# A change to a kernel

A Trainium2 kernel in raw Bass. Each change is traced through the code before it is run; then its result is given, and at the end why.

## The inputs

From the reference program:

~~~python
D_MODEL = 1024
BATCH = 1
SEQ = 256
DEPTH = 2
CTX_LEN = 256
GRID_W = 64
N_MOD = 6
CONV_DIM = 512
CONV_K = 31
MLA_HEADS = 8
Q_LORA = 384
KV_LORA = 256
QK_NOPE = 64
QK_ROPE = 32
V_HEAD = 64
QK_HEAD = QK_NOPE + QK_ROPE
AXIS_PAIRS = QK_ROPE // 4
ROPE_THETA = 10000.0
SOFTMAX_SCALE = 1.0 / math.sqrt(QK_HEAD)
Q_BLOCK = 128
GMLP_DIM = 512
GMLP_GROUPS = 8
GMLP_GROUP_DIM = GMLP_DIM // GMLP_GROUPS
CHUNK = 128
N_BRANCH = 3
COL_Q = 2 * CONV_DIM
COL_KV = COL_Q + Q_LORA
COL_KR = COL_KV + KV_LORA
COL_GM = COL_KR + QK_ROPE
COL_GATE = COL_GM + 2 * GMLP_DIM
IN_DIM = COL_GATE + N_BRANCH * D_MODEL
D_FF = 2816
N_EXPERTS = 8
TOP_K = 2
D_FF_EXPERT = 3584
MOE_BLOCK = 128
N_DENSE_LAYERS = (DEPTH + 1) // 2
N_MOE_LAYERS = DEPTH // 2
RMS_EPS = 1e-6
LN_EPS = 1e-5
kernel_name = "hybrid_conv_mla_gmlp_moe_dit"
~~~

The reference program's inputs, by name, type and shape:

~~~text
x: float32 [1, 256, 1024]
c: float32 [1, 1024]
ctx: float32 [1, 256, 1024]
c_ctx: float32 [1024]
w_mod: float32 [2, 1024, 6144]
b_mod: float32 [2, 6144]
norm_g: float32 [2, 4, 1024]
w_in: float32 [2, 1024, 5792]
b_gate: float32 [2, 3072]
conv_dw: float32 [2, 31, 512]
conv_db: float32 [2, 512]
conv_ln_g: float32 [2, 512]
conv_ln_b: float32 [2, 512]
w_conv_out: float32 [2, 512, 1024]
q_norm_g: float32 [2, 384]
w_uq: float32 [2, 384, 768]
kv_norm_g: float32 [2, 256]
w_ukv: float32 [2, 256, 1024]
w_attn_out: float32 [2, 512, 1024]
gmlp_ln_g: float32 [2, 512]
gmlp_ln_b: float32 [2, 512]
w_spatial: float32 [2, 8, 128, 128]
b_spatial: float32 [2, 8, 128]
w_gmlp_out: float32 [2, 512, 1024]
w_out: float32 [2, 1024, 1024]
ffn_w13: float32 [1, 1024, 5632]
ffn_w2: float32 [1, 2816, 1024]
router_w: float32 [1, 1024, 8]
moe_w13: float32 [1, 8, 1024, 7168]
moe_w2: float32 [1, 8, 3584, 1024]
~~~

## The kernel

This version passes the check below. Parts that the changes do not touch are left out, as marked.

~~~python
from contextlib import ExitStack
import numpy as np
import concourse.bass as bass
from concourse import mybir
F32 = mybir.dt.float32
F32R = mybir.dt.float32r
I32 = mybir.dt.int32
U32 = mybir.dt.uint32
ACT = mybir.ActivationFunctionType
ALU = mybir.AluOpType
AX = mybir.AxisListType
P = 128
D = 1024
KD = D // P
LAT = 256
TOK = 512
LAYERS = 2
HEADS = 8
QK_HEAD = 96
NOPE = 64
VH = 64
# ... lines 22 to 35 left out
TAPS_UNIT = (2, 3)
# ... lines 37 to 49 left out
HN = FFE // NB
# ... lines 51 to 69 left out
ESPLIT = 6
BLOCKS_MIN, BLOCKS_MAX = 4, 11
BLOCKS = BLOCKS_MAX + 1
VECS = 6
# ... lines 74 to 77 left out
MOD_COL = 256
def plan():
    chunks, accs = [], []
    for L in range(LAYERS):
        for t in ("kv0", "kv1", "kr", "q0", "q1", "q2"):
            chunks.append((t, L))
            accs.append((t, L))
        for i in range(4):
            for s in ("cg", "ca"):
                chunks.append((s, L, i))
                accs.append((s, L, i))
        chunks.append(("uk", L))
        accs += [("uk", L, j) for j in range(4)]
        chunks.append(("uv", L))
        accs += [("uv", L, t) for t in range(4)]
# ... lines 93 to 98 stand in the diff
                accs.append((s, L, i))
        for f in range(8):
            for key, fed in [(("gate", L, f, b), [("gate", L, f, b)]) for b in range(3)] + [
                    (("br", L, f), [("br", L, f, 0), ("br", L, f, 1)]), (("brg", L, f), [("br", L, f, 2)])]:
                chunks.append(key)
                accs += fed
        for f in range(8):
            chunks.append(("out", L, f))
            accs.append(("out", L, f))
# ... lines 108 to 122 left out
CHUNK, ACC, PART = plan()
# ... lines 124 to 130 left out
    def next(self, s, k=1):
        self.n[s] = self.n.get(s, 0) + k
        return self.n[s]
def build(nc, A, out):
    with ExitStack() as ctx:
        at = [16512]
        def place(name, shape, dt, where=None):
            size = 4 * int(np.prod(shape[1:]))
            if where is None:
                where = at[0]
                at[0] += (size + 31) // 32 * 32
            return nc.alloc_sbuf_tensor_at(name, shape, dt, offset=where)
        def sem(name):
            return ctx.enter_context(nc.semaphore(name))
        hres = place("hres", [P, KD, TOK], F32)
        par = [place(f"par{L}", [P, NPAR], F32) for L in range(LAYERS)]
        ident = place("ident", [P, P], F32)
        ones = place("ones", [P, P], F32)
        rope = place("rope", [P, LAT], F32)
# ... lines 150 to 153 left out
        rstd = place("rstd", [P, TOK], F32)
        rdiag = rstd[:, 0:2 * P].rearrange("p (t q) -> p t q", t=2)
        std_at = at[0]
        std = place("std", [P, TOK], F32)
        rcol = place("rcol", [P, 2], F32)
        fin_sq = place("fin_sq", [P, 2], F32)
        wsT_at = at[0]
        wsT = place("wsT", [P, 8, P], F32)
# ... lines 162 to 168 stand in the diff
        cs32 = place("cs32", [P, KD, 2], F32, at[0] + 1024)
        modrow = [place(f"modrow{i}", [P, 256], F32) for i in range(2)]
        base = at[0]
        raw = [place(f"raw{i}", [P, CH], F32) for i in range(RAW)]
        whi = [place(f"whi{i}", [P, CH], F32R) for i in range(SPLIT)]
        wlo = [place(f"wlo{i}", [P, CH], F32R) for i in range(SPLIT)]
        ah = place("ah", [P, KD, TOK], F32R)
# ... lines 176 to 180 left out
        oh = place("oh", [P, 4, TOK], F32R)
        ol = place("ol", [P, 4, TOK], F32R)
# ... lines 183 to 186 left out
        cnh = place("cnh", [P, 5, TOK], F32R)
        cnl = place("cnl", [P, 5, TOK], F32R)
# ... lines 189 to 193 left out
        UPW = 4 * 2 * (LAT + 2 * PAD) * 4
        up = place("up", [P, 4, 2, LAT + 2 * PAD], F32, w0)
        w1 = w0 + (UPW + 31) // 32 * 32
        mod_a = [place(f"mod_a{i}", [P, CH], F32, w) for i, w in enumerate((u0, u0 + 4096, w1 + 37888))]
        c32 = place("c32", [P, 5, TOK], F32, w1)
        sq5 = place("sq5", [P, 5, TOK], F32, w1 + 10240)
        csig = place("csig", [P, 2, TOK], F32, w1 + 20480)
        krt = place("krt", [P, 2, TOK], F32, w1 + 24576)
        kT = place("kT", [QK_HEAD, HEADS, TOK], F32, w1)
        V = place("V", [P, 4, HEADS * VH], F32, w1 + 16384)
# ... lines 204 to 210 stand in the diff
        sq4 = place("sq4", [P, 4, TOK], F32, w1 + 24576)
        mh = place("mh", [P, KD, TOK], F32R, w0)
        ml = place("ml", [P, KD, TOK], F32R, w0 + 16384)
        gsig = place("gsig", [P, 3, TOK], F32, w1 + 32768)
        msum = place("msum", [P, 2, TOK], F32, gm0 + 16384)
        y16 = place("y16", [P, KD, TOK], F32, u0)
        ysq = place("ysq", [P, 2, TOK], F32, u0 + 16384)
# ... lines 218 to 246 left out
        before = [place(f"before{i}", [P, 16], F32) for i in range(2)]
# ... lines 248 to 267 left out
        def ftok(t, k, nk=1):
            return hres[:, k:k + nk, LAT + t * P:LAT + (t + 1) * P]
        ps = [ctx.enter_context(nc.psum_tensor(f"bank{i}", [P, 512], F32)) for i in range(8)]
        acc_bank = ps[0:2]
        STAT, MISC = ps[2], ps[3]
        sc_bank = ps[4:6]
        TB = ps[6]
        o_bank = (ps[7], ps[3])
        const_landed = sem("const_landed")
# ... lines 277 to 283 left out
        chunk_used = sem("chunk_used")
        part = sem("part")
        acc_free = [sem("acc_free0"), sem("acc_free1")]
# ... lines 287 to 302 left out
        rdiag_ready = sem("rdiag_ready")
        norm_t = sem("norm_t")
        x_hi = sem("x_hi")
        x_lo = sem("x_lo")
        sub_ready = sem("sub_ready")
        sig_ready = sem("sig_ready")
        sc_ready = sem("sc_ready")
# ... lines 310 to 320 stand in the diff
        sp_psum = sem("sp_psum")
        sp_done = sem("sp_done")
        res_ready = sem("res_ready")
        tap_done = [sem(f"tap_done{i}") for i in range(4)]
        conv_sum = sem("conv_sum")
        raw_e = [sem(f"raw_e{i}") for i in range(ERAW)]
        e_hi = sem("e_hi")
# ... lines 328 to 356 left out
        def p_(L, name, i=0, n=1):
            c = PCOL[name] + i
            return par[L][:, c:c + n]
        def streams(n):
            return [(0, LAT, 0)] + ([(LAT, TOK, 1)] if n == TOK else [])
        def live(L):
            return TOK if L < LAYERS - 1 else LAT
        def mod_bank(v):
            return (STAT if 2 <= v < VECS else sc_bank[v % 2])[:, 0:256]
        def column_bank(v):
# ... lines 367 to 372 stand in the diff
            a = ACC[key]
            eng.wait_ge(acc_free[a % 2], a // 2 + 1)
        n_const = 2
        block = ctx.enter_context(nc.Block())
        @block.sync
        def _(sp):
            sp.dma_start(cs32[:], A["cvec"]).then_inc(c_landed, 16)
            sp.dma_start(sel8[:], A["sel8"]).then_inc(c_landed, 16)
            sp.dma_start(hres[:], A["xT"]).then_inc(xt_landed, 16)
            sp.dma_start(ones[:], A["ones"]).then_inc(ones_landed, 16)
            for i in range(MOD_START):
                sp.dma_start(mod_s[i][:], A["mod"][i]).then_inc(mods_landed[i], 16)
                if i == KD:
                    for L in range(LAYERS):
                        sp.dma_start(par[L][:], A["par"][L]).then_inc(par_landed, 16)
            total = len(CHUNK)
            for c in range(total):
                if c >= RAW:
                    sp.wait_ge(w_lo, c - RAW + 1)
                sp.dma_start(raw[c % RAW][:], A["dense"][c]).then_inc(raw_landed[c % RAW], 16)
                if c == RAW - 1:
# ... lines 394 to 402 stand in the diff
            sp.dma_start(iota[:], A["iota"]).then_inc(const_landed, 16)
            sp.dma_start(U[:], A["upper"]).then_inc(const_landed, 16)
            sp.dma_start(rw[:], A["rw"]).then_inc(const_landed, 16)
            sp.wait_ge(niter_ready, 1)
            n_iter = sp.value_load(niter_i[0:1, 0:1], min_val=BLOCKS_MIN, max_val=BLOCKS_MAX)
            first = sp.value_load(ids_i[0:1, 0:1], min_val=0, max_val=EXPERTS - 1)
            def fetch(expert, c, place_):
                sp.dma_start(eraw[place_ % ERAW][:], A["moe"][bass.ds(expert, 1), c].rearrange("a p n -> (a p) n")
                             ).then_inc(raw_e[place_ % ERAW], 16)
            for i in range(EPRE + ERAW):
                if i >= ERAW:
                    sp.wait_ge(e_lo, i - ERAW + 1)
                fetch(first, stored(i + (EFIRST if i < EPRE else -EPRE)), i)
            with sp.Fori(0, n_iter) as it:
                this = sp.value_load(ids_i[0:1, bass.ds(it, 1)], min_val=0, max_val=EXPERTS - 1)
                following = sp.value_load(ids_i[0:1, bass.ds(it + 1, 1)], min_val=0, max_val=EXPERTS - 1)
                for c in range(EN):
                    sp.wait_ge(e_lo, it * EN + (EPRE + c + 1))
# ... lines 421 to 423 left out
            sp.wait_ge(e_lo, n_iter * EN + (EPRE + ERAW))
            for half in range(2):
                sp.wait_ge(fin_ready, KD // 2 * (half + 1))
                ks = slice(KD // 2 * half, KD // 2 * (half + 1))
                sp.dma_start(out[:, ks, :], hres[:, ks, 0:LAT]).then_inc(out_landed, 16)
            sp.wait_ge(out_landed, 32)
        @block.gpsimd
        def _(pool):
# ... lines 432 to 434 left out
            pool.wait_ge(chunk_used, CHUNK[("brg", 0, 7)] + 1)
            for i in range(VECS * KD):
                if i == MOD_B - 1:
                    pool.wait_ge(chunk_used, CHUNK[("out", 0, 0)] + 1)
# ... lines 439 to 442 left out
        def _(pe):
            n = Counts()
            def mm3(dst, wh, wl, xh, xl, first, last):
                pe.matmul(dst, wh, xh, start=first, stop=False, skip_group_check=True)
                pe.matmul(dst, wh, xl, start=False, stop=False, skip_group_check=True)
                return pe.matmul(dst, wl, xh, start=False, stop=last, skip_group_check=True)
            def weights(key):
                c = CHUNK[key]
                pe.wait_ge(w_lo, c + 1)
                return whi[c % SPLIT], wlo[c % SPLIT]
            def bank(key):
                a = ACC[key]
                if a >= 2:
                    pe.wait_ge(acc_free[a % 2], a // 2)
                return acc_bank[a % 2]
            def column_tile(key, xh, xl, nk, ntok, off=0, acc=None, wait_x=None, signal=chunk_used):
                wh, wl = weights(key)
                b = bank(acc or key)
                for k in range(nk):
                    if wait_x is not None:
                        pe.wait_ge(x_lo, wait_x[k])
                    cols = slice(off + k * P, off + (k + 1) * P)
# ... lines 465 to 507 left out
            for L in range(LAYERS):
# ... lines 509 to 518 left out
                else:
# ... lines 520 to 522 left out
                    for k in range(KD):
                        pe.wait_ge(sq_ready, n.next(sq_ready))
                        mm = pe.matmul(STAT[:], ones[:], t16[:, k, :], start=(k == 0), stop=(k == KD - 1),
                                       skip_group_check=True)
# ... lines 527 to 547 left out
                wh, wl = weights(("uk", L))
                for j in range(4):
                    b = bank(("uk", L, j))
                    for k in range(2):
                        cols = slice(k * 512 + j * P, k * 512 + (j + 1) * P)
                        mm = mm3(b[:], wh[:, cols], wl[:, cols], cnh[:, k, :], cnl[:, k, :], k == 0, k == 1)
                    mm.then_inc(chunk_used if j == 3 else part, 1)
                wh, wl = weights(("uv", L))
                for t in range(4):
                    b = bank(("uv", L, t))
                    ts = slice(t * P, (t + 1) * P)
                    for k in range(2):
                        mm = mm3(b[:], cnh[:, k, ts], cnl[:, k, ts], wh[:, k * 512:(k + 1) * 512],
                                 wl[:, k * 512:(k + 1) * 512], k == 0, k == 1)
                    mm.then_inc(chunk_used if t == 3 else part, 1)
# ... lines 563 to 594 stand in the diff
                    lo, hi = keys_of(t)
                    nk = (hi - lo) // P
                    pe.wait_ge(pt_ready, base_u + u + 1)
# ... lines 598 to 622 stand in the diff
                    column_tile(("gu", L, i), ah, al, KD, nq)
                    if i == 0:
                        stat_bank()
                        if L == 0:
                            pe.wait_ge(mod_taken, 2)
                        taken(pe, ("gv", L, 3))
                        for k in range(4):
                            mm = pe.matmul(STAT[:, 0:nq], ones[:], vT[:, k, 0:nq], start=(k == 0), stop=(k == 3))
# ... lines 631 to 648 left out
                for i in range(4):
                    if L or i >= 2:
                        pe.wait_ge(sp_done, 4 * L + i - 1)
# ... lines 652 to 670 left out
                for f in range(8):
# ... lines 672 to 674 left out
                    if f >= 1:
                        pe.wait_ge(sq_ready, n.next(sq_ready))
                        pe.matmul(STAT[:, 0:nq], ones[:], ysq[:, (f - 1) % 2, 0:nq], start=(f == 1), stop=False,
                                  skip_group_check=True).then_inc(ysq_used, 1)
                pe.wait_ge(sq_ready, n.next(sq_ready))
                pe.matmul(STAT[:, 0:nq], ones[:], ysq[:, 1, 0:nq], start=False, stop=True,
                          skip_group_check=True).then_inc(sumsq_psum, 1)
                n.next(sumsq_psum)
                if L == 0:
# ... lines 684 to 686 left out
                    for k in range(KD):
                        pe.wait_ge(sq_ready, n.next(sq_ready))
                        mm = pe.matmul(STAT[:], ones[:], t16[:, k, :], start=(k == 0), stop=(k == KD - 1),
                                       skip_group_check=True)
# ... lines 691 to 698 left out
                if L == 0:
# ... lines 700 to 702 left out
                    for g, ng in enumerate(FF_GROUPS):
# ... lines 704 to 712 left out
                        for f in range(8):
# ... lines 714 to 716 left out
                            if g == 2 and f >= 1:
                                pe.wait_ge(sq_ready, n.next(sq_ready))
                                pe.matmul(STAT[:], ones[:], fh[:, (f - 1) % 2, :], start=(f == 1), stop=False,
                                          skip_group_check=True).then_inc(ysq_used, 1)
                        k0 += ng
                    pe.wait_ge(sq_ready, n.next(sq_ready))
                    pe.matmul(STAT[:], ones[:], fh[:, 1, :], start=False, stop=True,
                              skip_group_check=True).then_inc(sumsq_psum, 1)
# ... lines 725 to 745 left out
            pe.matmul(STAT[:, 16:24], ones[:], mask[:, 1, :], start=False, stop=True,
                      skip_group_check=True).then_inc(rank_psum, 1)
# ... lines 748 to 827 left out
            for pair in range(4):
                for i in range(2):
                    k = 2 * pair + i
                    for t in range(2):
                        mm = pe.matmul(ps[4 + pair][:, i * LAT + t * P:i * LAT + (t + 1) * P],
                                       macc[:, t, k * P:(k + 1) * P], rdiag[:, t, :], start=True, stop=True,
                                       skip_group_check=True)
                mm.then_inc(mt_psum, 1)
        @block.scalar
        def _(act):
# ... lines 838 to 847 left out
            def chain(ins):
                ins.then_inc(act_chain, 1)
                act.wait_ge(act_chain, n.next(act_chain))
            def await_acc(key, chunk=None):
# ... lines 852 to 854 left out
            def await_part(key, chunk):
# ... lines 856 to 858 left out
            def root(ntok, inv_n, which):
                act.wait_ge(sumsq_psum, n.next(sumsq_psum))
                nc.scalar.activation(std[:, 0:ntok], STAT[:, 0:ntok], ACT.Sqrt, bias=eps[:, which:which + 1],
                                     scale=inv_n).then_inc(std_ready, 1)
# ... lines 863 to 873 left out
            def copy_rows(v):
# ... lines 875 to 877 left out
                nc.scalar.copy(modrow[v % 2][:], mod_bank(v)).then_inc(mod_rows, 1)
# ... lines 879 to 881 left out
            for L in range(LAYERS):
# ... lines 883 to 899 left out
                def low_rank(t, name, ntok):
                    b, free = await_acc((name, L))
                    nc.scalar.copy(c32[:, t, 0:ntok], b[:, 0:ntok]).then_inc(free, 1)
                    act.wait_ge(free, ACC[(name, L)] // 2 + 1)
# ... lines 904 to 906 left out
                b, free = await_acc(("kr", L))
                nc.scalar.copy(krt[64:96, 0, LAT:TOK], b[64:96, LAT:TOK]).then_inc(sig_ready, 1)
                for t in range(3):
                    low_rank(2 + t, f"q{t}", nq)
                def low_norm(tiles, ntok, g_name):
                    for t in tiles:
                        act.wait_ge(norm_t, n.next(norm_t))
                        nc.scalar.copy(cnh[:, t, 0:ntok], sq5[:, t, 0:ntok]).then_inc(x_hi, 1)
                for i in range(4):
                    b, free = await_acc(("cg", L, i))
                    if i >= 2:
                        taken(act, ("ca", L, i - 2))
                    nc.scalar.activation(csig[:, i % 2, 0:nq], b[:, 0:nq], ACT.Sigmoid).then_inc(free, 1)
# ... lines 920 to 928 left out
                for j in range(4):
                    key = ("uk", L, j)
                    b, free = await_part(key, ("uk", L)) if j < 3 else await_acc(key, ("uk", L))
                    chain(nc.scalar.copy(kT[0:64, 2 * j, :], b[0:64, :]))
                    nc.scalar.copy(kT[0:64, 2 * j + 1, :], b[64:128, :]).then_inc(free, 1)
                taken(act, ("kr", L))
                chain(nc.scalar.copy(kT[64:96, :, :], krt[64:96, 0:1, :].broadcast_to([32, HEADS, TOK])))
                for t in range(4):
                    key = ("uv", L, t)
                    b, free = await_part(key, ("uv", L)) if t < 3 else await_acc(key, ("uv", L))
                    nc.scalar.copy(V[:, t, :], b[:]).then_inc(free, 1)
                units = UNITS[L]
# ... lines 941 to 958 stand in the diff
                        act.wait_ge(pt_psum, base_u + u + 1)
# ... lines 960 to 972 stand in the diff
                        if base_u + s >= 2:
                            act.wait_ge(pt_psum, base_u + s - 1)
# ... lines 975 to 986 stand in the diff
                for i in range(4):
                    b, free = await_acc(("gu", L, i))
                    nc.scalar.activation(uT[:, i, 0:nq], b[:, 0:nq], ACT.Gelu_apprx_tanh).then_inc(free, 1)
                    if i == 0:
                        for k in range(4):
                            act.wait_ge(sub_ready, n.next(sub_ready))
                            nc.scalar.activation(sq4[:, k, 0:nq], vT[:, k, 0:nq], ACT.Square).then_inc(sq_ready, 1)
                    if i == 1:
                        root(nq, 1.0 / CONV, 1)
                    if i == 2:
                        for k in range(4):
                            act.wait_ge(norm_t, n.next(norm_t))
                            nc.scalar.activation(vT[:, k, 0:nq], vT[:, k, 0:nq], ACT.Identity,
                                                 bias=p_(L, "gmlp_ln_b", k),
                                                 scale=p_(L, "gmlp_ln_g", k)).then_inc(vt_ready, 1)
                round_to(CHUNK[("gu", L, 3)] + 2)
                for c in range(nq // P):
                    act.wait_ge(vt_psum, n.next(vt_psum))
                    nc.scalar.copy(vtok[:, c, :], TB[:]).then_inc(vtok_ready, 1)
# ... lines 1006 to 1008 left out
                for i in range(4):
                    act.wait_ge(sp_done, 4 * L + i + 1)
                    nc.scalar.copy(gmh[:, i, 0:nq], uT[:, i, 0:nq]).then_inc(x_hi, 1)
                for f in range(8):
                    for b_ in range(3):
                        b, free = await_acc(("gate", L, f, b_))
                        nc.scalar.activation(gsig[:, b_, 0:nq], b[:, 0:nq], ACT.Sigmoid,
                                             bias=p_(L, "b_gate", 8 * b_ + f)).then_inc(free, 1)
                        if (f, b_) == (0, 0):
                            root(nq, 1.0 / CONV, 1)
                        if (f, b_) == (0, 1):
                            for i in range(4):
                                act.wait_ge(norm_t, n.next(norm_t))
                                nc.scalar.activation(vT[:, i, 0:nq], cacc[:, i, 0:nq], ACT.Silu,
                                                     bias=p_(L, "conv_ln_b", i),
                                                     scale=p_(L, "conv_ln_g", i)).then_inc(vt_ready, 1)
                                act.wait_ge(vt_ready, 8 * L + 4 + i + 1)
                                nc.scalar.copy(uch[:, i, 0:nq], vT[:, i, 0:nq]).then_inc(x_hi, 1)
                    round_to(CHUNK[("brg", L, f)] + 2)
                    act.wait_ge(norm_t, n.next(norm_t))
                    nc.scalar.copy(mh[:, f, 0:nq], msum[:, f % 2, 0:nq]).then_inc(x_hi, 1)
                for f in range(8):
                    b, free = await_acc(("out", L, f))
                    nc.scalar.copy(y16[:, f, 0:nq], b[:, 0:nq]).then_inc(free, 1)
                    act.wait_ge(free, ACC[("out", L, f)] // 2 + 1)
# ... lines 1034 to 1042 left out
                if L == 0:
# ... lines 1044 to 1047 left out
                    for g, ng in enumerate(FF_GROUPS):
                        for i in range(ng):
                            k = k0 + i
                            b, free = await_acc(("fa", k))
# ... lines 1052 to 1059 left out
                        for f in range(8):
                            b, free = await_acc(("f2", g, f))
# ... lines 1062 to 1141 left out
        def _(dve):
# ... lines 1143 to 1152 left out
            def chain(ins):
                ins.then_inc(dve_chain, 1)
                dve.wait_ge(dve_chain, n.next(dve_chain))
# ... lines 1156 to 1198 left out
            def taps(count):
                for _ in range(count):
                    if not taps_left:
                        return
                    L, i, t = min(taps_left[:2], key=lambda x: (x[2], x[1]))
                    taps_left.remove([L, i, t])
                    if t + 1 < TAPS:
                        taps_left.insert(0, [L, i, t + 1])
                    ns = live(L) // LAT
                    src = up[:, i, 0:ns, t:t + LAT]
                    acc = cacc[:, i, 0:ns * LAT].rearrange("p (s t) -> p s t", s=ns)
                    w = p_(L, "conv_dw", TAPS * i + t)
                    if t == 0:
                        ins = dve.tensor_scalar(acc, src, w, p_(L, "conv_db", i), ALU.mult, ALU.add)
                    else:
                        dve.wait_ge(tap_done[i], (TAPS - 1) * L + t)
                        ins = dve.scalar_tensor_tensor(acc, src, w, acc, ALU.mult, ALU.add)
                    ins.then_inc(tap_done[i] if t < TAPS - 1 else conv_sum, 1)
            def modulation(L, lo, hi):
                dve.wait_ge(modcol_done, VECS * L + hi // 8)
                cols = column_bank(VECS * L + lo // 8)[:, MOD_COL:MOD_COL + 96].rearrange("p (m s) -> p s m", s=2)
# ... lines 1220 to 1224 left out
                for s in range(2):
                    for w in range(2):
                        scale, gate = slice(24 * w + 8, 24 * w + 16), slice(24 * w + 16, 24 * w + 24)
# ... lines 1228 to 1236 left out
            for L in range(LAYERS):
# ... lines 1238 to 1250 left out
                b, free = await_acc(("kr", L))
                if L == 0:
                    dve.wait_ge(const_landed, 16 * n_const)
                dve.wait_ge(sig_ready, n.next(sig_ready))
                chain(dve.tensor_tensor(krt[64:96, 1, 0:LAT], b[96:128, 0:LAT], rope[96:128, :], ALU.mult))
                chain(dve.tensor_tensor(krt[64:96, 0, 0:LAT], b[64:96, 0:LAT], rope[64:96, :], ALU.mult))
                dve.tensor_tensor(krt[64:96, 0, 0:LAT], krt[64:96, 0, 0:LAT], krt[64:96, 1, 0:LAT],
                                  ALU.add).then_inc(free, 1)
                for t in range(3):
                    rest_to(CHUNK[(f"q{t}", L)] + 2)
                def low_norm(tiles, ntok, name):
                    invert(ntok)
                    for i, t in enumerate(tiles):
                        dve.scalar_tensor_tensor(sq5[:, t, 0:ntok], c32[:, t, 0:ntok], p_(L, name, i),
                                                 rstd[:, 0:ntok], ALU.mult, ALU.mult).then_inc(norm_t, 1)
# ... lines 1266 to 1268 left out
                for i in range(4):
                    rest_to(CHUNK[("cg", L, i)] + 2)
                    b, free = await_acc(("ca", L, i))
                    taken(dve, ("cg", L, i))
                    ns = nq // LAT
                    dve.tensor_tensor(up[:, i, 0:ns, PAD:PAD + LAT],
                                      b[:, 0:nq].rearrange("p (s t) -> p s t", s=ns),
                                      csig[:, i % 2, 0:nq].rearrange("p (s t) -> p s t", s=ns),
                                      ALU.mult).then_inc(free, 1)
                    taken(dve, ("ca", L, i))
                    taps_left.append([L, i, 0])
                    taps(TAPS_CA[i])
                    if i == 1:
                        low_norm((0, 1), TOK, "kv_norm_g")
                    if i == 2:
                        low_norm((2, 3, 4), nq, "q_norm_g")
                rest_to(CHUNK[("uk", L)] + 2)
# ... lines 1286 to 1311 stand in the diff
                        dve.wait_ge(sc_ready, base_u + s + 1)
# ... lines 1313 to 1327 stand in the diff
                    rest_to(CHUNK[("gv", L, i)] + 2)
                    taps(TAPS_GV)
                def centre(x):
                    chain(dve.tensor_scalar(rstd[:, 0:nq], STAT[:, 0:nq], 1.0 / CONV, None, ALU.mult))
                    for i in range(4):
                        dve.tensor_tensor(x[:, i, 0:nq], x[:, i, 0:nq], rstd[:, 0:nq], ALU.subtract).then_inc(sub_ready, 1)
                    dve.wait_ge(sub_ready, n.next(sub_ready, 4))
                rest_to(CHUNK[("gu", L, 0)] + 2)
                taps(TAPS_GV)
                dve.wait_ge(mean_psum, 2 * L + 1)
                centre(vT)
                rest_to(CHUNK[("gu", L, 1)] + 2)
                taps(TAPS_GV)
                invert(nq)
                for i in range(4):
                    dve.tensor_tensor(vT[:, i, 0:nq], vT[:, i, 0:nq], rstd[:, 0:nq], ALU.mult).then_inc(norm_t, 1)
# ... lines 1344 to 1350 left out
                for i in range(4):
# ... lines 1352 to 1357 left out
                    dve.tensor_tensor(uT[:, i, 0:nq], uT[:, i, 0:nq], msum[:, i % 2, 0:nq], ALU.mult).then_inc(sp_done, 1)
                    dve.wait_ge(sp_done, 4 * L + i + 1)
# ... lines 1360 to 1362 left out
                for i in range(4):
                    dve.tensor_tensor(cacc[:, i, 0:nq], cacc[:, i, 0:nq], rstd[:, 0:nq], ALU.mult).then_inc(norm_t, 1)
# ... lines 1365 to 1367 left out
                for f in range(8):
# ... lines 1369 to 1371 left out
                    for b_ in range(3):
                        key = ("br", L, f, b_)
                        b, free = (await_part(key, ("br", L, f)) if b_ == 0 else
                                   await_acc(key, (("br", L, f) if b_ == 1 else ("brg", L, f))))
                        if b_ == 0:
                            for gb in range(3):
                                taken(dve, ("gate", L, f, gb))
                            dve.tensor_tensor(m0, b[:, 0:nq], gsig[:, 0, 0:nq], ALU.mult).then_inc(free, 1)
                        else:
                            dve.tensor_tensor(gsig[:, b_, 0:nq], b[:, 0:nq], gsig[:, b_, 0:nq],
                                              ALU.mult).then_inc(free, 1)
                        dve.wait_ge(free, ACC[key] // 2 + 1)
                    chain(dve.tensor_tensor(m0, m0, gsig[:, 1, 0:nq], ALU.add))
                    dve.tensor_tensor(m0, m0, gsig[:, 2, 0:nq], ALU.add).then_inc(norm_t, 1)
# ... lines 1386 to 1391 left out
                if L == 0:
# ... lines 1393 to 1395 left out
                    for g, ng in enumerate(FF_GROUPS):
                        for i in range(ng):
                            k = k0 + i
                            rest_to(CHUNK[("fa", k)] + 2)
                            b, free = await_acc(("fg", k))
# ... lines 1401 to 1404 left out
                        for f in range(8):
                            b, free = await_acc(("f2", g, f))
# ... lines 1407 to 1563 left out
    kind, L = key[0], key[1]
# ... lines 1565 to 1645 left out
~~~

## The check

Each version is built for the chip and then run in the instruction-level simulator with its race detector on. The run must end, and the outputs must be finite and agree with the reference within bounds. A version can fail by a data race, a semaphore race, a deadlock, NaN or inf, wrong values, a read of memory that it has not written, or a refusal by the build. The simulator fills memory that was never written with NaN and refuses most reads of bytes that still belong to an earlier tile.

## Change 1, to the kernel above

~~~diff
--- before.py
+++ after.py
@@ -93,6 +93,9 @@
         for j in range(4):
             chunks.append(("uq", L, j))
             accs += [("uq", L, j, h) for h in range(2)]
+            if j:
+                accs.append(("ot", L, j - 1))
+        accs.append(("ot", L, 3))
         for s in ("gv", "gu"):
             for i in range(4):
                 chunks.append((s, L, i))
@@ -162,7 +165,7 @@
         bsp = place("bsp", [P, 4, P], F32)
         negmax = place("negmax", [P, 2], F32)
         rsum = place("rsum", [P, 2], F32)
-        rinv = place("rinv", [P, 2], F32)
+        rinv = place("rinv", [P, 4], F32)
         rowmax = place("rowmax", [P, 2], F32)
         moe_base = at[0]
         cst = place("cst", [P, KD, 32], F32)
@@ -204,7 +207,8 @@
         qT = place("qT", [QK_HEAD, 2, TOK], F32, w1 + 24576)
         pr = place("pr", [P, 2, TOK], F32, w1 + 28672)
         pT = place("pT", [P, 2, TOK], F32, w1 + 32768)
-        diag = place("diag", [P, 2, P], F32, w1 + 36864)
+        qT2 = place("qT2", [QK_HEAD, 2, TOK], F32, wsT_at)
+        otok = place("otok", [P, 4, P], F32, std_at)
         uT = place("uT", [P, 4, TOK], F32, w1)
         vT = place("vT", [P, 4, TOK], F32, w1 + 8192)
         vtok = place("vtok", [P, 4, CONV], F32, w1 + 16384)
@@ -310,11 +314,11 @@
         negmax_ready = sem("negmax_ready")
         exp_ready = sem("exp_ready")
         rinv_ready = sem("rinv_ready")
-        p_ready = sem("p_ready")
         pt_psum = sem("pt_psum")
         pt_ready = sem("pt_ready")
         o_psum = sem("o_psum")
         o_ready = sem("o_ready")
+        ot_psum = sem("ot_psum")
         vt_ready = sem("vt_ready")
         vt_psum = sem("vt_psum")
         vtok_ready = sem("vtok_ready")
@@ -367,6 +371,18 @@
             return STAT if 2 <= v < VECS else MISC
         UNITS = {L: [(j, h, t) for j in range(4) for h in range(2) for t in range(live(L) // P)]
                  for L in range(LAYERS)}
+        def pair_units(L):
+            return len(UNITS[L]) // 4
+        def query_pair(L, s):
+            j, r = divmod(s + 3, pair_units(L))
+            if s == 0:
+                return 0
+            return j if r == 0 and 1 <= j < 4 else None
+        def output_pair(L, s):
+            j, r = divmod(s - 3, pair_units(L))
+            return j - 1 if r == 0 and 1 <= j <= 4 else None
+        def qT_of(j):
+            return qT2 if j % 2 else qT
         def keys_of(t):
             return (0, TOK) if t < 2 else (LAT, TOK)
         def taken(eng, key):
@@ -394,9 +410,8 @@
                     sp.dma_start(ident[:], A["ident"]).then_inc(const_landed, 16)
                     sp.dma_start(rope[:], A["rope"]).then_inc(const_landed, 16)
                 for L in range(LAYERS):
-                    if c == CHUNK[("q0", L)]:
-                        if L:
-                            sp.wait_ge(sp_done, 4 * L)
+                    if c == CHUNK[("gv", L, 2)]:
+                        sp.wait_ge(sc_ready, sum(len(UNITS[i]) for i in range(L + 1)))
                         sp.dma_start(wsT[:], A["wsT"][L]).then_inc(layer_landed, 16)
                         sp.dma_start(bsp[:], A["bsp"][L]).then_inc(layer_landed, 16)
             sp.wait_ge(chunk_used, total)
@@ -563,32 +578,33 @@
                 xl_seen += 5
                 pe.wait_ge(x_lo, xl_seen)
                 units = UNITS[L]
+                def queries(j):
+                    wh, wl = weights(("uq", L, j))
+                    for hh_ in range(2):
+                        b = bank(("uq", L, j, hh_))
+                        for k in range(3):
+                            cols = slice((k * 2 + hh_) * P, (k * 2 + hh_ + 1) * P)
+                            mm = mm3(b[:, 0:nq], wh[:, cols], wl[:, cols], cnh[:, 2 + k, 0:nq],
+                                     cnl[:, 2 + k, 0:nq], k == 0, k == 2)
+                        mm.then_inc(chunk_used if hh_ else part, 1)
                 def scores(u):
                     j, h, t = units[u]
                     if (h, t) == (0, 0):
-                        wh, wl = weights(("uq", L, j))
-                        for hh_ in range(2):
-                            b = bank(("uq", L, j, hh_))
-                            for k in range(3):
-                                cols = slice((k * 2 + hh_) * P, (k * 2 + hh_ + 1) * P)
-                                mm = mm3(b[:, 0:nq], wh[:, cols], wl[:, cols], cnh[:, 2 + k, 0:nq],
-                                         cnl[:, 2 + k, 0:nq], k == 0, k == 2)
-                            mm.then_inc(chunk_used if hh_ else part, 1)
                         taken(pe, ("uv", L, 3))
+                        taken(pe, ("uq", L, j, 0))
                         taken(pe, ("uq", L, j, 1))
                     if base_u + u >= 2:
                         pe.wait_ge(exp_ready, base_u + u - 1)
                     lo, hi = keys_of(t)
-                    pe.matmul(sc_bank[u % 2][:, 0:hi - lo], qT[:, h, t * P:(t + 1) * P],
+                    pe.matmul(sc_bank[u % 2][:, 0:hi - lo], qT_of(j)[:, h, t * P:(t + 1) * P],
                               kT[:, 2 * j + h, lo:hi], start=True, stop=True).then_inc(sc_ready, 1)
                 def turn(u):
                     lo, hi = keys_of(units[u][2])
-                    pe.wait_ge(p_ready, base_u + u + 1)
+                    pe.wait_ge(exp_ready, base_u + u + 1)
                     if base_u + u:
                         pe.wait_ge(pt_ready, base_u + u)
                     for i in range((hi - lo) // P):
-                        mm = pe.matmul(TB[:, i * P:(i + 1) * P], pr[:, u % 2, i * P:(i + 1) * P], diag[:, u % 2, :],
-                                       start=True, stop=True, skip_group_check=True)
+                        mm = pe.transpose(TB[:, i * P:(i + 1) * P], pr[:, u % 2, i * P:(i + 1) * P], ident[:])
                     mm.then_inc(pt_psum, 1)
                 def values(u):
                     j, h, t = units[u]
@@ -598,25 +614,37 @@
                     if base_u + u >= 2:
                         pe.wait_ge(o_ready, base_u + u - 1)
                     for i in range(nk):
-                        mm = pe.matmul(o_bank[u % 2][64 * h:64 * h + 64, 0:P],
+                        mm = pe.matmul(o_bank[u % 2][:, 0:VH], pT[:, u % 2, i * P:(i + 1) * P],
                                        V[:, lo // P + i, (2 * j + h) * VH:(2 * j + h + 1) * VH],
-                                       pT[:, u % 2, i * P:(i + 1) * P], start=(i == 0), stop=(i == nk - 1))
+                                       start=(i == 0), stop=(i == nk - 1))
                     mm.then_inc(o_psum, 1)
+                def outputs(j):
+                    pe.wait_ge(o_ready, base_u + (j + 1) * pair_units(L))
+                    b = bank(("ot", L, j))
+                    for t in range(nq // P):
+                        mm = pe.transpose(b[:, t * P:(t + 1) * P], otok[:, t, :], ident[:])
+                    mm.then_inc(ot_psum, 1)
                 base_u = 0 if L == 0 else len(UNITS[0])
                 stat_bank()
-                for s in range(len(units) + 3):
+                if L == 0:
+                    pe.wait_ge(const_landed, 16 * n_const)
+                for s in range(len(units) + 4):
+                    if s == 0:
+                        queries(0)
                     if s < len(units):
                         scores(s)
                     if 2 <= s <= len(units) + 1:
                         turn(s - 2)
-                    if s >= 3:
+                    if output_pair(L, s) is not None:
+                        outputs(output_pair(L, s))
+                    if 3 <= s <= len(units) + 2:
                         values(s - 3)
-                    if L == 0 and s >= KD and s % KD == 0:
+                    if s and query_pair(L, s) is not None:
+                        queries(query_pair(L, s))
+                    if L == 0 and s >= KD and s % KD == 0 and s <= len(units):
                         turn_rows(1 + s // KD)
                     if L == 0 and s < (VECS - 2) * KD:
                         mod_chunk()
-                if L == 0:
-                    pe.wait_ge(const_landed, 16 * n_const)
                 for i in range(4):
                     column_tile(("gv", L, i), ah, al, KD, nq)
                 for i in range(4):
@@ -941,18 +969,18 @@
                 base_u = 0 if L == 0 else len(UNITS[0])
                 if L == 0:
                     act.wait_ge(const_landed, 16 * n_const)
-                for s in range(len(units) + 3):
-                    if L == 0 and s >= KD and s % KD == 0:
+                def take_queries(j):
+                    for hh_ in range(2):
+                        key = ("uq", L, j, hh_)
+                        b, free = (await_acc if hh_ else await_part)(key, ("uq", L, j))
+                        if nq == TOK:
+                            nc.scalar.copy(qT_of(j)[64:96, hh_, LAT:TOK], b[64:96, LAT:TOK])
+                        nc.scalar.copy(qT_of(j)[0:64, hh_, 0:nq], b[0:64, 0:nq]).then_inc(sig_ready, 1)
+                for s in range(len(units) + 4):
+                    if L == 0 and s >= KD and s % KD == 0 and s <= len(units):
                         copy_rows(1 + s // KD)
-                    if s < len(units):
-                        j, h, t = units[s]
-                        if (h, t) == (0, 0):
-                            for hh_ in range(2):
-                                key = ("uq", L, j, hh_)
-                                b, free = (await_acc if hh_ else await_part)(key, ("uq", L, j))
-                                if nq == TOK:
-                                    nc.scalar.copy(qT[64:96, hh_, LAT:TOK], b[64:96, LAT:TOK])
-                                nc.scalar.copy(qT[0:64, hh_, 0:nq], b[0:64, 0:nq]).then_inc(sig_ready, 1)
+                    if s == 0:
+                        take_queries(0)
                     if 2 <= s <= len(units) + 1:
                         u = s - 2
                         lo, hi = keys_of(units[u][2])
@@ -960,13 +988,6 @@
                         if base_u + u >= 2:
                             act.wait_ge(o_psum, base_u + u - 1)
                         nc.scalar.copy(pT[:, u % 2, 0:hi - lo], TB[:, 0:hi - lo]).then_inc(pt_ready, 1)
-                    if 1 <= s <= len(units):
-                        u = s - 1
-                        act.wait_ge(rinv_ready, base_u + u + 1)
-                        if base_u + u >= 2:
-                            act.wait_ge(pt_psum, base_u + u - 1)
-                        nc.scalar.activation(diag[:, u % 2, :], ident[:], ACT.Copy,
-                                             scale=rinv[:, u % 2:u % 2 + 1]).then_inc(p_ready, 1)
                     if s < len(units):
                         lo, hi = keys_of(units[s][2])
                         act.wait_ge(negmax_ready, base_u + s + 1)
@@ -975,12 +996,21 @@
                         nc.scalar.activation(pr[:, s % 2, 0:hi - lo], sc_bank[s % 2][:, 0:hi - lo], ACT.Exp,
                                              bias=negmax[:, s % 2:s % 2 + 1], scale=SCALE,
                                              accum_out=rsum[:, s % 2:s % 2 + 1]).then_inc(exp_ready, 1)
-                    if s >= 3:
+                    out_j = output_pair(L, s)
+                    if out_j is not None:
+                        act.wait_ge(ot_psum, 4 * L + out_j + 1)
+                    if 3 <= s <= len(units) + 2:
                         u = s - 3
                         j, h, t = units[u]
+                        act.wait_ge(rinv_ready, base_u + u + 1)
                         act.wait_ge(o_psum, base_u + u + 1)
-                        nc.scalar.copy(oh[64 * h:64 * h + 64, j, t * P:(t + 1) * P],
-                                       o_bank[u % 2][64 * h:64 * h + 64, 0:P]).then_inc(x_hi, 1)
+                        nc.scalar.activation(otok[:, t, 64 * h:64 * h + 64], o_bank[u % 2][:, 0:VH], ACT.Copy,
+                                             scale=rinv[:, u % 4:u % 4 + 1]).then_inc(o_ready, 1)
+                    if out_j is not None:
+                        b = acc_bank[ACC[("ot", L, out_j)] % 2]
+                        nc.scalar.copy(oh[:, out_j, 0:nq], b[:, 0:nq]).then_inc(x_hi, 1)
+                    if s and query_pair(L, s) is not None:
+                        take_queries(query_pair(L, s))
                 for i in range(4):
                     b, free = await_acc(("gv", L, i))
                     nc.scalar.activation(vT[:, i, 0:nq], b[:, 0:nq], ACT.Gelu_apprx_tanh).then_inc(free, 1)
@@ -1286,26 +1316,19 @@
                 rest_to(CHUNK[("uv", L)] + 2)
                 units = UNITS[L]
                 base_u = 0 if L == 0 else len(UNITS[0])
+                def turn_queries(j):
+                    for hh_ in range(2):
+                        key = ("uq", L, j, hh_)
+                        b, free = (await_acc if hh_ else await_part)(key, ("uq", L, j))
+                        dve.wait_ge(sig_ready, n.next(sig_ready))
+                        chain(dve.tensor_tensor(rstd[64:96, 0:LAT], b[96:128, 0:LAT], rope[96:128, :], ALU.mult))
+                        chain(dve.tensor_tensor(rstd[64:96, LAT:TOK], b[64:96, 0:LAT], rope[64:96, :], ALU.mult))
+                        dve.tensor_tensor(qT_of(j)[64:96, hh_, 0:LAT], rstd[64:96, 0:LAT], rstd[64:96, LAT:TOK],
+                                          ALU.add).then_inc(free, 1)
+                        taken(dve, key)
                 for s in range(len(units) + 4):
-                    if s < len(units):
-                        j, h, t = units[s]
-                        if (h, t) == (0, 0):
-                            for hh_ in range(2):
-                                key = ("uq", L, j, hh_)
-                                b, free = (await_acc if hh_ else await_part)(key, ("uq", L, j))
-                                dve.wait_ge(sig_ready, n.next(sig_ready))
-                                chain(dve.tensor_tensor(rstd[64:96, 0:LAT], b[96:128, 0:LAT], rope[96:128, :], ALU.mult))
-                                chain(dve.tensor_tensor(rstd[64:96, LAT:TOK], b[64:96, 0:LAT], rope[64:96, :], ALU.mult))
-                                dve.tensor_tensor(qT[64:96, hh_, 0:LAT], rstd[64:96, 0:LAT], rstd[64:96, LAT:TOK],
-                                                  ALU.add).then_inc(free, 1)
-                                taken(dve, key)
-                    if 1 <= s <= len(units):
-                        u = s - 1
-                        i = u % 2
-                        dve.wait_ge(exp_ready, base_u + u + 1)
-                        if base_u + u >= 2:
-                            dve.wait_ge(p_ready, base_u + u - 1)
-                        dve.reciprocal(rinv[:, i:i + 1], rsum[:, i:i + 1]).then_inc(rinv_ready, 1)
+                    if s == 0:
+                        turn_queries(0)
                     if s < len(units):
                         lo, hi = keys_of(units[s][2])
                         i = s % 2
@@ -1313,15 +1336,21 @@
                         chain(dve.tensor_reduce(rowmax[:, i:i + 1], sc_bank[i][:, 0:hi - lo], AX.X, ALU.max))
                         dve.tensor_scalar(negmax[:, i:i + 1], rowmax[:, i:i + 1], -SCALE, None,
                                           ALU.mult).then_inc(negmax_ready, 1)
-                    if s >= 4:
-                        u = s - 4
-                        j, h, t = units[u]
+                    if 1 <= s <= len(units):
+                        u = s - 1
+                        dve.wait_ge(exp_ready, base_u + u + 1)
+                        if base_u + u >= 4:
+                            dve.wait_ge(o_ready, base_u + u - 3)
+                        dve.reciprocal(rinv[:, u % 4:u % 4 + 1], rsum[:, u % 2:u % 2 + 1]).then_inc(rinv_ready, 1)
+                    taps(TAPS_UNIT[L])
+                    out_j = output_pair(L, s)
+                    if out_j is not None:
                         dve.wait_ge(x_hi, n.next(x_hi))
-                        rows = slice(64 * h, 64 * h + 64)
-                        dve.tensor_tensor(ol[rows, j, t * P:(t + 1) * P], o_bank[u % 2][rows, 0:P],
-                                          oh[rows, j, t * P:(t + 1) * P].bitcast(F32),
-                                          ALU.subtract).then_inc(o_ready, 1)
-                    taps(TAPS_UNIT[L])
+                        a = ACC[("ot", L, out_j)]
+                        dve.tensor_tensor(ol[:, out_j, 0:nq], acc_bank[a % 2][:, 0:nq],
+                                          oh[:, out_j, 0:nq].bitcast(F32), ALU.subtract).then_inc(acc_free[a % 2], 1)
+                    if s and query_pair(L, s) is not None:
+                        turn_queries(query_pair(L, s))
                 if L == 0:
                     modulation(0, 16, 48)
                 for i in range(4):
~~~

### Trace

1. Hunks in order.
   - `plan()`: each layer gains accs `("ot", L, 0..3)`, with ot0 placed after uq1, ot1 after uq2, ot2 and ot3 after uq3. Chunks are unchanged.
   - `rinv` grows from 2 to 4 columns.
   - `diag` goes. `qT2` is laid over `wsT`, and `otok` over `std`.
   - `p_ready` goes and `ot_psum` comes.
   - Helpers `pair_units`, `query_pair`, `output_pair` and `qT_of` are added.
   - The SP load of `wsT`/`bsp` moves to chunk `gv 2`, behind `sc_ready`.
   - PE: `queries(j)` is hoisted out of `scores`, `turn` becomes a transpose by `ident`, `values` swaps its operands, `outputs(j)` is added, and the loop runs to `len(units) + 4`.
   - ACT: `take_queries` is added, the diag activation is removed, a scaled write goes to `otok`, and `oh` is copied from the acc bank.
   - DVE: `turn_queries` is added, the reciprocal uses four slots, and `ol` is subtracted from the acc bank and increments `acc_free`.

2. Sizes. `qT2` is [96, 2, 512] fp32, 2*512*4 = 4096 bytes. `wsT` is 8*128*4 = 4096 bytes. `otok` is 4*128*4 = 2048 bytes, and `std` is 512*4 = 2048. Both overlays fit exactly.

3. Is `wsT` overwritten while `qT2` is live? SP waits `sc_ready` for the total of units up to and including this layer. Every score matmul has then completed, so no reader of `qT2` remains. In the other direction, layer 1's `qT2` writes at `take_queries(1)` follow layer 0's spatial products by a long dependency chain through `sp_done`, the gmlp branch and the output. That closes.

4. Does `std` still hold something when `otok` is first written at s=3? ACT waits `rinv_ready` first. DVE issues that reciprocal after `low_norm((2, 3, 4), ...)`, whose `invert` is the reader of `std`; its chained results fed `norm_t`. The body of `invert` is left out, but its results are consumed before attention. No fault is shown.

5. Layer 0 schedule. `live(0)` is 512, so there are 4*2*4 = 32 units and `pair_units` is 8.
   - `query_pair`: s+3 = 8, 16, 24 gives s = 5, 13, 21 for j = 1, 2, 3. At s=29, j=4 is rejected.
   - `output_pair`: s-3 = 8, 16, 24, 32 gives s = 11, 19, 27, 35 for pairs 0 to 3. The loop ends at s=35, so the last is included.
   - PE order is q0, q1(5), ot0(11), q2(13), ot1(19), q3(21), ot2(27), ot3(35), which equals the acc order in `plan()`.

6. Layer 0, `outputs(0)` at s=11 waits `o_ready` >= 8. ACT has written `otok` for u=7 at its s=10, after `values(7)` on PE at s=10. This is satisfied. ACT at s=11 waits `ot_psum` >= 1 before overwriting `otok` for u=8, so the write-after-read is held. DVE waits `x_hi` before it reads `oh` and then frees the bank.

7. Slots of `rinv`. The reciprocal for u waits `o_ready` >= u-3, meaning unit u-4 is consumed, and u-4 shares slot u%4. `rsum[u%2]` is overwritten by exp u+2, which waits `negmax_ready` u+3. DVE produces that after the reciprocal for u, which sits one iteration earlier on the same strict FIFO. That closes.

8. The transpose reads `pr` after `exp_ready` and uses `ident` after `const_landed`, a wait now placed ahead of the loop. In `values`, `pT` slice [128 keys, 128 queries] is stationary and `V` [128, 64] is moving, giving [128 queries, 64] in `o_bank[u % 2][:, 0:VH]`. The contraction is over keys and the shapes are legal. The per-query scale `rinv` is now per partition, as required.

9. Layer 1 schedule. `live(1)` is `LAT` = 256, so t takes 2 values, there are 4*2*2 = 16 units, and `pair_units` is 4.
   - `query_pair`: s+3 = 4, 8, 12 gives s = 1, 5, 9 for j = 1, 2, 3.
   - `output_pair`: s-3 = 4, 8, 12, 16 gives s = 7, 11, 15, 19 for pairs 0 to 3.
   - PE order is q0, q1(1), q2(5), ot0(7), q3(9), ot1(11), ot2, ot3.
   - The acc order is q0, q1, ot0, q2, ot1, q3, ot2, ot3. These two orders differ. Does anything tolerate it?

10. Number the layer's accs from q0: q0 is 0, 1; q1 is 2, 3; ot0 is 4; q2 is 5, 6; ot1 is 7; q3 is 8, 9. `bank(key)` does `pe.wait_ge(acc_free[a % 2], a // 2)`, so each acc waits until every earlier acc of its parity has been freed. Shifting all numbers by the layer's base does not change which accs share a bank.
   - PE at s=5 runs `queries(2)`. The first half, acc 5, needs acc 3 (q1 h1) freed. DVE frees it in `turn_queries(1)`, so this half proceeds.
   - The second half, acc 6, needs acc 4 freed, and that is ot0.

11. Who frees ot0? Only the DVE subtraction with `.then_inc(acc_free[a % 2], 1)` under `out_j`, at s=7. It waits `x_hi` from the ACT copy of `oh` at s=7, which follows `act.wait_ge(ot_psum, 4 * L + out_j + 1)`. `ot_psum` comes from PE's `outputs(0)` at s=7, and PE stands at s=5 inside `queries(2)`. Matmuls stay in program order on PE, so `outputs(0)` cannot overtake.

12. Could another increment lift `acc_free` early? `take_queries` increments `sig_ready` only; `turn_queries` increments `free` once per half. The uk and uv copies increment once each. The number of increments of a parity equals the number of accs of that parity consumed, so the count stays one short. ACT and DVE at s=5 wait for q2's second half through `await_acc`, so they also stop. The cycle is PE q2 h1 -> DVE ot0 -> ACT -> PE `outputs(0)` -> PE q2 h1.

13. Could layer 0 fail earlier? SP stops before chunk `gv 2` until 32 scores are done, and the scores need only chunks that precede it. The rounding helpers' bodies are left out, so how far they run ahead is not visible; an overrun there would stall too, not corrupt. `o_bank` odd is MISC and now covers all four quadrants. The Trainium skill's PSUM page says `first_mm` clears bits, not data, so finished modulation columns in that bank keep their values.

14. Weighing. The sizes, the overlays and layer 0's order hold. The certain fault is layer 1's order: PE waits for an accumulator bank that only its own later `outputs(0)` can release, on every schedule. No race or wrong value was found ahead of it. The forecast is a deadlock in layer 1's attention at s=5.

Verdict before the run: it deadlocks (chance of passing: 3 in 100).

### Result

The version deadlocked.

~~~text
DeadlockException: Deadlock detected!
simulate(): machine quiescent with 28 timeline(s) still parked — deadlock:
  core 0 I-10777: parked on SemWait { wait: SyncWait { sync_type: semaphore, id: 111, ant_name: Some("chunk_used"), wait_mode: sem_ge_imm, wait_value: Some(163), wait_reg: None }, receive_overhead_ns: 8 }
  core 0 I-13435: parked on SemWait { wait: SyncWait { sync_type: semaphore, id: 111, ant_name: Some("chunk_used"), wait_mode: sem_ge_imm, wait_value: Some(163), wait_reg: None }, receive_overhead_ns: 11 }
  core 0 I-14575: parked on SemWait { wait: SyncWait { sync_type: semaphore, id: 96, ant_name: Some("barrier_Pool_Activation_PE_DVE_SP_gather"), wait_mode: sem_ge_imm, wait_value: Some(4), wait_reg: None }, receive_overhead_ns: 8 }
  core 0 I-565: parked on SemWait { wait: SyncWait { sync_type: semaphore, id: 161, ant_name: Some("sc_ready"), wait_mode: sem_ge_imm, wait_value: Some(48), wait_reg: None }, receive_overhead_ns: 0 }
  core 0 I-6632: parked on SemWait { wait: SyncWait { sync_type: semaphore, id: 113, ant_name: Some("acc_free0"), wait_mode: sem_ge_imm, wait_value: Some(97), wait_reg: None }, receive_overhead_ns: 29 }
[cut]
~~~

## Trying a fix

Steps 9 to 11 found it. I-6632 parks on `acc_free0` >= 97, fitting PE's `("uq", 1, 2, 1)` waiting for `("ot", 1, 0)`; I-10777 and I-13435 at `chunk_used` >= 163 fit ACT and DVE awaiting that chunk. `plan()` must list layer 1's accumulators in issue order.

~~~diff
--- before.py
+++ after.py
@@ -94,7 +94,7 @@
             chunks.append(("uq", L, j))
             accs += [("uq", L, j, h) for h in range(2)]
-            if j:
-                accs.append(("ot", L, j - 1))
-        accs.append(("ot", L, 3))
+            if j > L:
+                accs.append(("ot", L, j - 1 - L))
+        accs += [("ot", L, j) for j in range(3 - L, 4)]
         for s in ("gv", "gu"):
             for i in range(4):
~~~

Layer 0 keeps its order; layer 1 becomes q0, q1, q2, ot0, q3, ot1, ot2, ot3, as issued. Numbered from q0, ot0 is 6 and waits for 4, freed at s=5; q3's second half is 8 and waits for ot0, freed at s=7. Each layer still has 12 entries here, so later parities stay. The remaining risk is a later fault in layer 1 or wrong values that the deadlock hid; left-out consumers of `oh` and `ol` weigh most. Chance of passing: 83 in 100.

The patched version passed the check.

The run confirms the order of accumulators in `plan()` for both layers; it was simulated and not run on a chip. The patch cures the fault and adds no wait, and `query_pair` still fetches queries three turns ahead in layer 1. Tying the parked count to `("uq", 1, 2, 1)` rests on left-out feed-forward counts. `j > L` is tied to the layer's number and not computed from `pair_units`, so other unit counts would need a fresh comparison; no other printed place needs the mend. The try says that `plan()` must list layer 1's accumulators in issue order; that suffices, but the waits in `bank` need it only within each parity.

## Why change 1 failed

The deciding rule is the code's own: `bank` lets an accumulator start once all lower numbers of its parity are freed, so within each parity the numbers in `plan()` must rise in the order in which PE issues them. The Trainium skill's TensorE page adds that matmuls keep program order on PE, so a chip would hang too (not run). Before the change the list held no `("ot", ...)` entries, and the `uq` halves were issued in plan order in both layers.

The trace in hindsight. The forecast was right, and steps 9 to 11 decided it. One step is false in a detail: step 13 says that SP stops before chunk `gv 2`, but in the loop `sp.dma_start(raw[c % RAW][:], A["dense"][c])` comes ahead of the wait on `sc_ready`, so SP issues chunk `gv 2` and stops before the chunk after it. This does not change the forecast, since the scores need only chunks ahead of `gv 2`. Step 4 rested on the left-out body of `invert`, and step 13 left the rounding helpers open; the first run settled only that neither stopped it before layer 1's pair 2. The pass of the patched version, which alters only `plan()`, supports the overlays, the `rinv` slots and the late `wsT` load in the simulator, though none of them was tested alone. The trace named no second fault, and none showed.

To carry over. When several producers share alternating banks by a planned number, write out the issue order for each layer's own unit count and compare it with the plan; an order right for 32 units can be wrong for 16.
